# A change to a kernel

A Trainium2 kernel in raw Bass. Each change is traced through the code before it is run; then its result is given, and at the end why.

## The inputs

From the reference program:

~~~python
D_MODEL = 2048
BATCH = 1
SEQ = 256
DEPTH = 2
N_MIXERS = 4
EPS = 1e-6
SSM_D_INNER = 2 * D_MODEL
SSM_HEAD_DIM = 64
SSM_N_HEADS = SSM_D_INNER // SSM_HEAD_DIM
SSM_N_GROUPS = 8
SSM_HEADS_PER_GROUP = SSM_N_HEADS // SSM_N_GROUPS
SSM_D_STATE = 128
SSM_CONV = 4
SSM_CHUNK = 128
SSM_CONV_DIM = SSM_D_INNER + 2 * SSM_N_GROUPS * SSM_D_STATE
SSM_IN_DIM = SSM_D_INNER + SSM_CONV_DIM + SSM_N_HEADS
NSA_N_HEADS = 16
NSA_HEAD_DIM = D_MODEL // NSA_N_HEADS
NSA_KV_GROUPS = 4
NSA_HEADS_PER_GROUP = NSA_N_HEADS // NSA_KV_GROUPS
NSA_KV_DIM = NSA_KV_GROUPS * NSA_HEAD_DIM
NSA_CMP_STRIDE = 16
NSA_CMP_BLOCK = 2 * NSA_CMP_STRIDE
NSA_CMP_HIDDEN = 256
NSA_SEL_BLOCK = 64
NSA_TOP_N = 16
NSA_WINDOW = 512
NSA_Q_BLOCK = 32
NSA_IN_DIM = NSA_N_HEADS * NSA_HEAD_DIM + 6 * NSA_KV_DIM + 3 * NSA_N_HEADS
NSA_FORCE = 1e4
GDN_QK_HEADS = 16
GDN_V_HEADS = 32
GDN_HEAD_DIM = 128
GDN_KEY_DIM = GDN_QK_HEADS * GDN_HEAD_DIM
GDN_VAL_DIM = GDN_V_HEADS * GDN_HEAD_DIM
GDN_CONV = 4
~~~

The reference program's inputs, by name, type and shape:

~~~text
x: float32 [1, 256, 2048]
mix_norm: float32 [2, 2048]
ffn_norm: float32 [2, 2048]
ssm_w_in: float32 [1, 2048, 10304]
ssm_conv_w: float32 [1, 4, 6144]
ssm_conv_b: float32 [1, 6144]
ssm_dt_bias: float32 [1, 64]
ssm_a_log: float32 [1, 64]
ssm_d: float32 [1, 64]
ssm_norm: float32 [1, 4096]
ssm_w_out: float32 [1, 4096, 2048]
nsa_w_in: float32 [1, 2048, 5168]
nsa_q_norm: float32 [1, 128]
nsa_k_norm: float32 [1, 128]
nsa_cmp_pos: float32 [1, 32, 128]
nsa_cmp_k_w1: float32 [1, 4096, 256]
nsa_cmp_k_w2: float32 [1, 256, 128]
nsa_cmp_v_w1: float32 [1, 4096, 256]
nsa_cmp_v_w2: float32 [1, 256, 128]
nsa_w_out: float32 [1, 2048, 2048]
gdn_w_in: float32 [0, 2048, 12352]
gdn_conv_w: float32 [0, 4, 8192]
gdn_a_log: float32 [0, 32]
gdn_dt_bias: float32 [0, 32]
gdn_norm: float32 [0, 128]
gdn_w_out: float32 [0, 4096, 2048]
sgu_w_in: float32 [0, 2048, 8192]
sgu_norm: float32 [0, 4096]
sgu_w_s: float32 [0, 16, 128, 128]
sgu_b_s: float32 [0, 16, 128]
sgu_w_out: float32 [0, 4096, 2048]
ffn_w_gu: float32 [2, 2048, 11264]
ffn_conv_w: float32 [2, 3, 5632]
ffn_conv_b: float32 [2, 5632]
ffn_w_down: float32 [2, 5632, 2048]
~~~

## The kernel

This version passes the check below. Parts that the changes do not touch are left out, as marked.

~~~python
from contextlib import ExitStack
import numpy as np
import concourse.bass as bass
from concourse import mybir
P = 128
T = 256
L = 128
D_TILES = 2048 // P
RING = 4
UNIT = 8
WARM = 12
EPS = 1e-6
# ... lines 13 to 16 left out
HEADS = GROUPS * GH
S_TILES = XT_G * GROUPS
FFN_TILES = 5632 // P
KVG = 4
HPG = 4
NCMP = T // 16 - 1
CMP_L = 32
CMP_N = 2 * KVG * NCMP
KVS_ORDER = [0, 1, 2, 3, 8, 9, 10, 11, 4, 5, 6, 7, 12, 13, 14, 15]
CMP_GAPS = [3, 4, 5, 5, 6, 7, 8, 8, 9, 10, 11, 11, 12, 13, 14, 14]
FOLD_BANK = [2, 6]
# ... lines 28 to 33 stand in the diff
ALU = mybir.AluOpType
AX = mybir.AxisListType
X_PIECES = ((0, 4), (4, 8), (8, 12), (12, 14), (14, 16))
# ... lines 37 to 39 left out
CONST = {}
_at = 0
for _name, _n in (("mix_norm", 2 * D_TILES), ("ffn_norm", 2 * D_TILES), ("ssm_conv_w", 6 * GROUPS * 4),
# ... lines 43 to 48 left out
class Phase:
    def __init__(self, before, blocks, tiles, dram, first_tile=0, per_body=2, banks=None, together=1, first_banks=None):
        self.unit0 = before.unit0 + before.units if before else -PLAIN_UNITS
        self.tile0 = before.tile0 + before.tiles if before else 0
# ... lines 53 to 70 left out
class Woven(Phase):
# ... lines 72 to 74 left out
        self.order, at = [], 0
# ... lines 76 to 86 left out
    def source(self, v):
        k, c = self.order[v]
        n = UNIT * P
        if k is None:
            part = slice(c % 8 * n // 2, (c % 8 + 1) * n // 2)
            return self.inner[c // 8 * 2:c // 8 * 2 + 2, :, part].rearrange("m p n -> p m n")
        return self.dram[self.tile_order[k], :, c * n:(c + 1) * n]
def trunk(nc, x_in, consts_in, head_in, w_ssm_in, w_ssm_out, w_gu0, w_gu1, w_down0, w_down1, w_nsa_in,
# ... lines 95 to 111 left out
    with ctx:
        def sb(name, shape, dt=F32, on=None):
            return (on or ctx).enter_context(nc.sbuf_tensor(name, shape, dt))
        def sem(name):
            return ctx.enter_context(nc.semaphore(name))
# ... lines 117 to 122 left out
        ones = sb("ones", [P, P])
        ident = sb("ident", [P, P])
        eps = sb("eps", [P, 2])
# ... lines 126 to 128 left out
        psq = sb("psq", [P, T])
# ... lines 130 to 132 left out
        with ExitStack() as st:
            with ExitStack() as st2:
# ... lines 135 to 138 left out
                wdt = sb("wdt", [P, D_TILES, HEADS], F32, st2)
# ... lines 140 to 163 left out
        with ExitStack() as st:
            with ExitStack() as st2:
                cin = [sb(f"cin{i}", [P, CMP_L * CMP_N], F32R, st2) for i in range(2)]
            o_nsa = sb("o_nsa", [P, D_TILES, 2 * T], F32R, st)
            kv = sb("kv", [P, 24, T], F32, st)
            q = sb("q", [P, D_TILES, T], F32, st)
            chid = sb("chid", [P, 4, KVG * NCMP], F32, st)
            w2 = sb("w2", [P, 4, P], F32, st)
            kvt = sb("kvt", [P, KVG, 4, P], F32, st)
# ... lines 173 to 180 stand in the diff
            prc = sb("prc", [P, 3, 2, ROWS], F32, st)
            msk = sb("msk", [P, 3 * L], F32, st)
            mskc = sb("mskc", [P, 2, NCMP], F32, st)
# ... lines 184 to 186 left out
            cf = sb("cf", [P, HPG, 6], F32, st)
# ... lines 188 to 194 left out
            kdiag = q[:, 0:8].rearrange("p a t -> p (a t)").rearrange("p (n k) -> p n k", k=L)
            keys = [kc[:, 0:2, NCMP:], kc[:, 2:4, NCMP:], kv[:, 16:18], kv[:, 18:20]]
            krc = sb("krc", [P, KVG * NCMP], F32, st)
# ... lines 198 to 203 stand in the diff
            return ps[1 if is_body(G, KVG - 1) else 2][:, 480:480 + 2 * HPG]
        ps = [ctx.enter_context(nc.psum_tensor(f"ps{i}", [P, 2 * T], F32)) for i in range(4)]
        po = ctx.enter_context(nc.psum_tensor("po", [P, 2, 2 * T], F32))
# ... lines 207 to 209 left out
        def out_banks(G, h):
            return pq[:, :, 0:L] if is_body(G, KVG - 1) and h == HPG - 1 else po[:, :, h % 2 * L:(h % 2 + 1) * L]
# ... lines 212 to 224 left out
        ones_set, ident_set, eps_set = sem("ones_set"), sem("ident_set"), sem("eps_set")
# ... lines 226 to 250 left out
        h_formed, hid_rounded, hid_ready = sem("h_formed"), sem("hid_rounded"), sem("hid_ready")
        w2_landed, cin_formed, cin_rounded, cin_ready = sem("w2_landed"), sem("cin_formed"), sem("cin_rounded"), sem("cin_ready")
        chid_ready, cmp_copied, cmp_folded = sem("chid_ready"), sem("cmp_copied"), sem("cmp_folded")
# ... lines 254 to 259 stand in the diff
        gexp_ready, gsig_step, gt_done, gt_ready = sem("gexp_ready"), sem("gsig_step"), sem("gt_done"), sem("gt_ready")
        qsq_ready, qss_done, qstd_ready, rq_step = sem("qsq_ready"), sem("qss_done"), sem("qstd_ready"), sem("rq_step")
        kstd_turned, qstd_turned = sem("kstd_turned"), sem("qstd_turned")
        floor_set, mask_zero, mask_ready = sem("floor_set"), sem("mask_zero"), sem("mask_ready")
        cmp_masked, cmp_max = sem("cmp_masked"), sem("cmp_max")
        staged, scores_done, masked, nm_ready, exp_done = sem("staged"), sem("scores_done"), sem("masked"), sem("nm_ready"), sem("exp_done")
        den_step, cf_ready, probs_ready, turned_p, pt0_ready = sem("den_step"), sem("cf_ready"), sem("probs_ready"), sem("turned_p"), sem("pt0_ready")
        o_done, pt1_ready, o_rounded, o_ready = sem("o_done"), sem("pt1_ready"), sem("o_rounded"), sem("o_ready")
        def loop(eng, first, n, body):
# ... lines 269 to 272 left out
            elif n - first > 2:
# ... lines 274 to 283 left out
        XN_READY = [4, 4 + D_TILES, 4 + 2 * D_TILES, 4 + 3 * D_TILES]
        def norm_weight(n, m):
            at = CONST["ffn_norm" if n % 2 else "mix_norm"] + n // 2 * D_TILES
            return cst[:, bass.ds(m + at, 1)]
        def is_body(i, n):
            return isinstance(i, int) and i == n
        def slot_of(G, h):
            return (0, 2, 1, 0)[h] if is_body(G, KVG - 1) else h % 2
# ... lines 292 to 298 left out
        def _(sp):
# ... lines 300 to 329 left out
            sp.wait_ge(out_stored, 16 * D_TILES)
        @block.scalar
        def _(act):
            act.dma_start(cst[:, 0:D_TILES], consts_in[:, 0:D_TILES]).then_inc(gains_landed, 16)
            act.wait_ge(eps_set, 1)
            act.activation(rstd[:, 0:2], eps[:], ACT.Sqrt)
            def round_unit(c, n, i=0, step=0):
# ... lines 337 to 342 left out
                act.activation(w_hi[:, slot, 0:n * P], raw[:, slot, 0:n * P], ACT.Copy).then_inc(unit_rounded, 1)
            def take_cross(p, i, k, n=T):
# ... lines 345 to 349 left out
                act.activation(cross[:, (p.tile0 + k) % 2, 0:n], bank(p, i, k)[:, n:2 * n], ACT.Copy).then_inc(cross_copied, 1)
            def stream_std(n):
# ... lines 352 to 354 left out
                act.activation(rstd[:], total, ACT.Sqrt, scale=1.0 / (times * D_TILES * P), bias=eps[:, 0:1]).then_inc(std_ready, 1)
# ... lines 356 to 359 left out
            act.dma_start(cst[:, D_TILES:N_CONST], consts_in[:, D_TILES:N_CONST]).then_inc(consts_landed, 16)
            act.dma_start(hc[:], head_in).then_inc(consts_landed, 16)
            def first_high(k):
                act.wait_ge(xy_ready, k + 1)
                act.activation(xn[:, 4 * k:4 * k + 4, 0:T], xy[k][:], ACT.Copy).then_inc(xn_rounded, 1)
# ... lines 365 to 371 left out
            def dt_part(v):
                if v == 0:
                    act.wait_ge(dt_done, 1)
                    act.activation(dt_two[:], ps[4][:, 0:T], ACT.Copy).then_inc(dt_copied, 1)
# ... lines 376 to 383 left out
                elif v == 11:
                    act.wait_ge(cum_ready, 2)
                    act.activation(wcum[0:HEADS, 6], wcum[0:HEADS, 5], ACT.Copy, scale=-1.0).then_inc(ncum_ready, 1)
                    act.activation(wcum[0:HEADS, 7, 0], wcum[0:HEADS, 5, 0], ACT.Exp, scale=-1.0,
                                   bias=wcum[0:HEADS, 5, 0, L - 1:L]).then_inc(wend_ready, 1)
# ... lines 389 to 391 left out
            def conv_first(p, g, k, c):
# ... lines 393 to 395 left out
                act.activation(cv[:], xpad[:, 3:3 + T], ACT.Identity, scale=cst[:, bass.ds(n * 4 + (CONST["ssm_conv_w"] + 3), 1)],
                               bias=cst[:, bass.ds(n + CONST["ssm_conv_b"], 1)]).then_inc(conv_begun, 1)
# ... lines 398 to 470 left out
            def weighted(n, m, p):
                act.wait_ge(tile_out, p.tile0 + 1 + m)
                act.activation(xn[:, bass.ds(m, 1), 0:T], resid[:, bass.ds(m, 1)], ACT.Copy, scale=norm_weight(n, m)).then_inc(xn_rounded, 1)
# ... lines 474 to 489 left out
            def ffn(l, p_gu, p_down):
                def body(j, nxt):
                    jj = j + l * FFN_TILES
                    gate_at = 2 if is_body(j, 0) else 1
                    for v in range(4):
# ... lines 495 to 499 left out
                        if v == gate_at + 1:
                            act.wait_ge(tile_out, p_gu.tile0 + 1 + 2 * j)
                            act.wait_ge(gate_act, jj)
                            act.activation(gcv[:], gpad[:, 2:2 + T], ACT.Identity,
                                           scale=cst[:, bass.ds(j * 3 + (CONST["ffn_conv_w"] + 3 * l * FFN_TILES + 2), 1)],
                                           bias=cst[:, bass.ds(j + (CONST["ffn_conv_b"] + l * FFN_TILES), 1)]).then_inc(gconv_begun, 1)
# ... lines 506 to 509 left out
                        if v == 3:
                            take_cross(p_gu, j, 1)
                            act.wait_ge(h_formed, jj + 1)
                            act.activation(hid[:, bass.ds(j, 1), 0:T], up[:].rearrange("p (o t) -> p o t", o=1), ACT.Copy).then_inc(hid_rounded, 1)
# ... lines 514 to 531 left out
            def cin_round(i):
                act.wait_ge(cin_formed, i + 1)
                act.activation(cin[i][:, 0:CMP_L * CMP_N].rearrange("p (l n) -> p l n", l=CMP_L)[:, :, 0:KVG * NCMP],
                               cin_f[i].rearrange("p l g n -> p l (g n)"), ACT.Copy).then_inc(cin_rounded, 1)
# ... lines 536 to 539 left out
            def key_std():
                act.wait_ge(kss_done, 1)
                act.activation(ksq[0], ps[6][:], ACT.Sqrt, scale=1.0 / P, bias=eps[:, 0:1]).then_inc(kstd_ready, 1)
            def cmp_copy(i):
                act.wait_ge(unit_used, p.unit0 + p.inner_at[8 * i + 7] + 1)
                act.wait_ge(cin_ready, 2)
                act.activation(halves[i], ps[7][0:CMP_N, 0:T], ACT.Copy).then_inc(cmp_copied, 1)
# ... lines 547 to 550 left out
            def values_turned(g):
                act.wait_ge(vt_done, g + 1)
                act.activation(kvt[:, g].rearrange("p a d -> p (a d)"), ps[2 + g][:], ACT.Copy).then_inc(vt_ready, 1)
# ... lines 554 to 567 left out
            def exps(G, h):
                u = slot_of(G, h)
                act.wait_ge(nm_ready, G * HPG + (h + 1))
                for b in range(3):
                    for c in range(2):
                        rows = prc[:, u, c, 0:NCMP] if b == 0 else prs[u][:, b - 1, 0:L] if c == 0 else prs[u][:, b - 1, L:3 * L]
                        last = act.activation(rows, rows, ACT.Exp, scale=rq[:, c, h:h + 1],
                                              bias=nm[:, h, 2 * b + c:2 * b + c + 1], accum_out=den[:, h, 2 * b + c:2 * b + c + 1])
                last.then_inc(exp_done, 1)
# ... lines 577 to 583 stand in the diff
                               ACT.Copy).then_inc(o_rounded, 1)
# ... lines 585 to 616 stand in the diff
                    elif v == 1:
                        values_turned(1)
                        values_turned(2)
                    elif v == 2:
# ... lines 621 to 623 left out
                    elif v == 4:
                        act.wait_ge(kss_done, 2)
                        act.activation(krc[:], ps[6][:, P:P + KVG * NCMP], ACT.Sqrt, scale=1.0 / P,
                                       bias=eps[:, 0:1]).then_inc(kstd_ready, 1)
# ... lines 628 to 633 stand in the diff
                pt0_copy(G - 1, 3)
                exps(G, 1)
                o_round(G - 1, 3)
                late_round(0)
                pt0_copy(G, 0)
                exps(G, 2)
                pt0_copy(G, 1)
                o_round(G, 0)
                exps(G, 3)
                pt0_copy(G, 2)
                late_round(1)
                o_round(G, 1)
                late_round(2)
                pt0_copy(G, 3)
                o_round(G, 2)
                o_round(G, 3)
# ... lines 650 to 655 left out
        def _(pe):
            def gemm_unit(p, i, v, x, n=T):
# ... lines 658 to 661 left out
                before = p.bank_age
                if p.first_banks and is_body(i, 1):
                    pe.wait_ge(tile_out, p.tile0)
                elif cut == 0 and not (p.first_banks and is_body(i, 0)) and (not isinstance(i, int) or t + i * p.per_body >= before):
                    pe.wait_ge(tile_out, t - before + 1 + i * p.per_body)
                pe.wait_ge(unit_split, p.unit0 + v + 1 + i * p.body)
                blocks(acc, x, range(k0, k0 + p.sizes[v]), slot, p.blocks, n)
            def blocks(acc, x, kbs, slot, n_blocks, n=T, quarters=False, b0=0, last=True):
                for b, kb in enumerate(kbs, b0):
# ... lines 671 to 674 left out
                    mm = pe.matmul(acc[:, 0:2 * n], w_hi[:, slot, cols], x[:, kb, 0:2 * n], start=False, stop=(kb == n_blocks - 1),
                                   skip_group_check=True)
                if last:
                    mm.then_inc(unit_used, 1)
            def cmp_unit(p, v, u):
# ... lines 680 to 685 left out
                for b in range(4):
# ... lines 687 to 690 left out
                    mm = pe.matmul(acc, rows, lo, start=False, stop=(l == CMP_L - 1))
                mm.then_inc(unit_used, 1)
            def cmp_fold(i):
# ... lines 694 to 697 left out
                for f in range(2):
                    mm = pe.matmul(ps[FOLD_BANK[i]][:, f * KVG * NCMP:(f + 1) * KVG * NCMP], halves[i][:, f * P:(f + 1) * P],
                                   fold[0:CMP_N], start=True, stop=True)
                mm.then_inc(cmp_folded, 1)
            def stream_norm(n):
                pe.wait_ge(ssq_step, D_TILES * n)
                pe.matmul(ps[2][:, 0:T], ones[:], ssq[:], start=True, stop=True).then_inc(ssum_done, 1)
            def gemm_first(n, p):
                second = [c for k, c in p.plan(0)].index(1)
                for v in range(p.body):
                    if v == 0:
                        pe.wait_ge(xn_ready, XN_READY[n] - D_TILES // 2)
# ... lines 710 to 724 left out
            for c, (m0, m1) in enumerate(X_PIECES):
                pe.wait_ge(xsq_ready, c + 1)
                for m in range(m0, m1):
                    mm = pe.matmul(ps[2][m % 4 * ROWS:(m % 4 + 1) * ROWS, 0:T], ones[:, 0:ROWS], xsq[:, m], start=(m < 4), stop=(m >= D_TILES - 4))
                if c < 3:
                    constants(3)
            mm.then_inc(xss_summed, 1)
# ... lines 732 to 738 left out
            pe.matmul(ps[2][:, T:2 * T], ones[:], xss[:], start=True, stop=True).then_inc(ssum_done, 1)
            for kb in range(1, D_TILES):
                mm = plain_block(kb)
            mm.then_inc(tile0_done, 1)
            pe.wait_ge(wdt_landed, 16)
            for kb in range(D_TILES):
                mm = pe.matmul(ps[4][kb % 2 * HEADS:(kb % 2 + 1) * HEADS, 0:T], wdt[:, kb], xg[kb // 4][:, kb % 4],
                               start=(kb < 2), stop=(kb >= D_TILES - 2))
            mm.then_inc(dt_done, 1)
# ... lines 748 to 753 left out
            def turn_dt():
                pe.wait_ge(ncum_ready, 1)
                pe.wait_ge(wend_ready, 1)
                for a, src in enumerate((wcum[0:HEADS, 4, 0], wcum[0:HEADS, 4, 1], wcum[0:HEADS, 6, 0], wcum[0:HEADS, 6, 1],
                                         wcum[0:HEADS, 7, 0])):
                    mm = pe.transpose(ps[3][:, a * HEADS:(a + 1) * HEADS], src, ident[0:HEADS, 0:HEADS])
                mm.then_inc(tk_formed, 1)
            def scan_turn(g):
# ... lines 762 to 771 left out
                pe.transpose(ps[4][:, 2 * L:3 * L], bc[:, 0, 0:L], ident[:]).then_inc(turned, 1)
# ... lines 773 to 776 left out
            def scan_y(g):
# ... lines 778 to 780 left out
                for h in range(GH):
# ... lines 782 to 785 left out
                    mm = pe.matmul(y[:, L:T], xw[:, xh], cex[:, h], start=False, stop=True)
                mm.then_inc(y_done, 1)
            def scan_sumsq(g):
                pe.wait_ge(sq_summed, g + 1)
                pe.matmul(ps[4][:, 0:T], ones[:], xdt[:, 0, 0:T], start=True, stop=True).then_inc(gss_done, 1)
# ... lines 791 to 833 left out
            def key_sums():
                pe.wait_ge(ksq_ready, 4)
                for n in range(4):
                    mm = pe.matmul(ps[6][n * ROWS:(n + 1) * ROWS, :], ones[:, 0:ROWS], ksq[n], start=True, stop=True)
                mm.then_inc(kss_done, 1)
            def turn_key_roots():
                pe.wait_ge(kstd_ready, 1)
                for a in range(KVG):
                    mm = pe.matmul(ps[6][:, a * KVG:(a + 1) * KVG], ksq[0][:, a * L:(a + 1) * L], pick, start=True, stop=True)
                mm.then_inc(kstd_turned, 1)
            def key_scales():
                pe.wait_ge(kdiag_ready, 2)
                pe.wait_ge(chid_ready, 1)
                for n in range(4):
                    pe.matmul(ps[2 + n][:], ones[:], kdiag[:, 4 * n:4 * n + 4], start=True, stop=True).then_inc(kbc_done, 1)
            def turn_values(g):
                pe.wait_ge(tile_out, ph["kvs"].tile0 + 12 + g + 1)
                pe.wait_ge(k_ready, g + 1)
                for a in range(4):
                    tile = (12, 20)[a // 2] + g
                    mm = pe.transpose(ps[2 + g][:, a * P:(a + 1) * P], kv[:, tile, (a % 2) * L:(a % 2 + 1) * L], ident[:])
                mm.then_inc(vt_done, 1)
# ... lines 856 to 866 left out
            def compressed():
                pe.wait_ge(w2_landed, 16)
                pe.wait_ge(chid_ready, 2)
                for m in range(2):
                    mm = pe.matmul(ps[6][:, 0:KVG * NCMP], w2[:, m], chid[:, m], start=(m == 0), stop=(m == 1))
                mm.then_inc(kcmp_done, 1)
                for g in range(KVG):
                    for m in range(2):
                        mm = pe.matmul(ps[7][0:NCMP, g * P:(g + 1) * P], chid[:, 2 + m, g * NCMP:(g + 1) * NCMP], w2[:, 2 + m],
                                       start=(m == 0), stop=(m == 1))
                mm.then_inc(vcmp_done, 1)
            def turn_gates():
                pe.wait_ge(gexp_ready, 1)
                pe.wait_ge(vcmp_out, 1)
                for c in range(2):
                    mm = pe.transpose(ps[7][:, c * 48:(c + 1) * 48], gate[0:48, c * L:(c + 1) * L], ident[0:48, 0:48])
                mm.then_inc(gt_done, 1)
# ... lines 884 to 893 stand in the diff
                pe.wait_ge(masked, G * HPG + 1)
                pe.wait_ge(cmp_masked, G * HPG + 1)
                for c in range(2):
                    mm = pe.matmul(q_std_t(G)[:, c * HPG:(c + 1) * HPG], psq[:, c * L:(c + 1) * L], pick, start=True, stop=True)
                mm.then_inc(qstd_turned, 1)
            def scores(G, h):
                pe.wait_ge(masked, G * HPG + h)
                if h and not is_body(G, KVG - 1):
                    pe.wait_ge(rq_step, G + 1)
                pe.wait_ge(tile_out, ph["q"].tile0 + (h + 1) + G * HPG)
                n = NCMP + L
                pe.matmul(ps[2][:, 0:n], q_st[:, h, 0:L], kcf[:, bass.ds(G * (NCMP + T), n)], start=True, stop=True)
                pe.matmul(ps[2][:, n:n + NCMP + T], q_st[:, h, L:T], kcf[:, bass.ds(G * (NCMP + T), NCMP + T)], start=True, stop=True)
                pe.matmul(ps[3][:, 0:L], q_st[:, h, 0:L], kvf[:, bass.ds((G + 16) * T, L)], start=True, stop=True)
                mm = pe.matmul(ps[3][:, L:3 * L], q_st[:, h, L:T], kvf[:, bass.ds((G + 16) * T, T)], start=True, stop=True)
                mm.then_inc(scores_done, 1)
            def turn_probs(G, h):
                u = slot_of(G, h)
                pe.wait_ge(probs_ready, G * HPG + (h + 1))
                pe.wait_ge(pt0_ready, G * HPG + h)
                pe.wait_ge(pt1_ready, G * HPG + h)
                for b in range(2):
# ... lines 916 to 922 stand in the diff
                pe.wait_ge(staged, G + 1)
                pe.wait_ge(pt0_ready, G * HPG + (h + 1))
                pe.wait_ge(pt1_ready, G * HPG + (h + 1))
                if not isinstance(G, int) or 1 <= G * HPG + h < D_TILES - 1:
                    pe.wait_ge(o_ready, G * HPG + h)
                for b in range(2):
# ... lines 929 to 970 stand in the diff
                    elif v == 1:
                        turn_values(3)
                        compressed()
                    elif v == 3:
                        pe.wait_ge(ksq_ready, 5)
                        pe.matmul(ps[6][:, P:P + KVG * NCMP], ones[:], kcsq, start=True, stop=True).then_inc(kss_done, 1)
                    elif v == 5:
                        turn_gates()
            def next_unit(u):
                gemm_unit(ph["nsa_out"], 0, u, o_nsa)
            def half_unit(u, half):
                p = ph["nsa_out"]
                k, c = p.plan(0)[u]
                if not half:
                    pe.wait_ge(unit_split, p.unit0 + u + 1)
# ... lines 986 to 991 stand in the diff
                next_unit(0)
                outputs(G - 1, 2)
                query_sums(G)
                scores(G, 1)
                turn_query_roots(G)
                turn_probs(G - 1, 3)
                pe.wait_ge(rq_step, G + 1)
                next_unit(1)
                scores(G, 2)
                outputs(G - 1, 3)
                turn_probs(G, 0)
                scores(G, 3)
                turn_probs(G, 1)
                outputs(G, 0)
                pe.wait_ge(masked, D_TILES)
                next_unit(2)
                turn_probs(G, 2)
                outputs(G, 1)
                half_unit(3, 0)
                turn_probs(G, 3)
                outputs(G, 2)
                outputs(G, 3)
# ... lines 1014 to 1016 left out
            pe.wait_ge(o_ready, D_TILES)
            for v in range(RING, ph["nsa_out"].body):
                gemm_unit(ph["nsa_out"], 0, v, o_nsa)
            spacer(4, kv[:, 16])
            gemm(ph["nsa_out"], o_nsa, first=1)
            ffn(1, ph["gu1"], ph["down1"])
        @block.vector
        def _(dve):
            TT, TS, STT = dve.tensor_tensor, dve.tensor_scalar, dve.scalar_tensor_tensor
            def split_unit(c, n, i=0, step=0):
# ... lines 1027 to 1030 left out
                TT(w_lo[:, slot, 0:n * P], raw[:, slot, 0:n * P], w_hi[:, slot, 0:n * P].bitcast(F32), ALU.subtract).then_inc(unit_split, 1)
            def tile_sum(p, i, k, dst, n=T):
                dve.wait_ge(cross_copied, p.tile0 + k + 1 - PLAIN_TILES + i * p.per_body)
                summed = TT(dst, bank(p, i, k)[:, 0:n], cross[:, (p.tile0 + k) % 2, 0:n], ALU.add)
                if p.tile0 in SCALED:
                    summed.then_inc(raw_sum, 1)
                    dve.wait_ge(raw_sum, SCALED[p.tile0] + k + 1 + i * p.per_body)
                    TT(dst, dst, rstd[:] if len(dst.shape) == 2 else rstd[:].unsqueeze(1), ALU.mult).then_inc(tile_out, 1)
# ... lines 1039 to 1045 left out
            dve.memset(eps[:, 1:2], EPS * P).then_inc(eps_set, 1)
            dve.memset(xpad[:, 0:3], 0.0).then_inc(pad_set, 1)
            def scaled(k):
                TT(xy[k][:], xg[k][:], rstd[:].unsqueeze(1).broadcast_to([P, 4, T]), ALU.mult).then_inc(xy_ready, 1)
            def rest(k):
                dve.wait_ge(xn_rounded, k + 1)
                TT(xn[:, 4 * k:4 * k + 4, T:2 * T], xy[k][:], xn[:, 4 * k:4 * k + 4, 0:T].bitcast(F32), ALU.subtract).then_inc(xn_ready, 1)
# ... lines 1053 to 1088 left out
            def dt_part(v):
# ... lines 1090 to 1103 left out
                if v == 7:
                    dve.wait_ge(a_exp, 1)
                    link(TS(h[6], h[4], hc[:, 1:2], -1.0, ALU.mult, ALU.mult))
                    for c in range(2):
                        dve.tensor_tensor_scan(wcum[0:HEADS, 5, c], ones[0:HEADS, 0:L], wcum[0:HEADS, 6, c], 0.0,
                                               ALU.mult, ALU.add).then_inc(cum_ready, 1)
            def conv_pad(p, g, k):
                if is_body(g, 0) and k == 0:
                    dve.wait_ge(tile0_done, 1)
                    TT(xpad[:, 3:3 + T], bank(p, g, k)[:, 0:T], rstd[:], ALU.mult).then_inc(tile_out, 1)
# ... lines 1114 to 1224 left out
            def ffn(l, p_gu, p_down):
                dve.memset(gpad[:, 0:2], 0.0).then_inc(gpad_set, 1)
                dve.wait_ge(gpad_set, l + 1)
                def body(j, nxt):
                    jj = j + l * FFN_TILES
                    gate_at = 2 if is_body(j, 0) else 1
                    for v in range(4):
# ... lines 1232 to 1237 left out
                        if v == gate_at + 1:
                            dve.wait_ge(gconv_begun, jj + 1)
                            for a in (1, 0):
                                STT(gcv[:], gpad[:, a:a + T], cst[:, bass.ds(j * 3 + (CONST["ffn_conv_w"] + 3 * l * FFN_TILES + a), 1)],
                                    gcv[:], ALU.mult, ALU.add).then_inc(gtap, 1)
                                if a:
                                    dve.wait_ge(gtap, jj * 2 + 1)
                        if v == 3:
# ... lines 1246 to 1249 left out
                            TT(up[:], up[:], gact[:], ALU.mult).then_inc(h_formed, 1)
                            dve.wait_ge(hid_rounded, jj + 1)
                            row = hid[:, bass.ds(j, 1)].rearrange("p o t -> p (o t)")
                            TT(row[:, T:2 * T], up[:], row[:, 0:T].bitcast(F32), ALU.subtract).then_inc(hid_ready, 1)
# ... lines 1254 to 1268 left out
            TT(kqn[:], col("k_norm"), col("q_norm"), ALU.mult).then_inc(kqn_ready, 1)
# ... lines 1270 to 1278 left out
            def cin_rest(i):
# ... lines 1280 to 1282 left out
                TT(both[:, :, n:2 * n], cin_f[i].rearrange("p l g n -> p l (g n)"), both[:, :, 0:n].bitcast(F32), ALU.subtract).then_inc(cin_ready, 1)
            def norm_keys(n):
                dve.wait_ge(kqn_ready, 1)
                dve.wait_ge(kbc_done, n + 1)
                STT(keys[n], keys[n], kqn[:], ps[2 + n][:].rearrange("p (a t) -> p a t", a=2), ALU.mult, ALU.mult).then_inc(k_ready, 1)
# ... lines 1288 to 1291 left out
            def key_diagonals(half):
                a = slice(2 * KVG * half, 2 * KVG * (half + 1))
                TT(kdiag[:, a], ident[:].unsqueeze(1).broadcast_to([P, 2 * KVG, L]), krs[:, a].unsqueeze(2).broadcast_to([P, 2 * KVG, L]),
                   ALU.mult).then_inc(kdiag_ready, 1)
# ... lines 1296 to 1312 left out
            def mask(G, h):
                u = slot_of(G, h)
                dve.wait_ge(scores_done, G * HPG + (h + 1))
                if is_body(G, KVG - 1):
                    dve.wait_ge(turned_p, G * HPG - 1 + max(h - 1, 0))
                elif h or not is_body(G, 0):
                    dve.wait_ge(turned_p, G * HPG + (h - 1))
                TT(prc[:, u, :, 0:NCMP], ps[2][:, 0:2 * (NCMP + L)].rearrange("p (c n) -> p c n", c=2)[:, :, 0:NCMP], mskc[:], ALU.add).then_inc(cmp_masked, 1)
                for b in range(2):
                    for c, cut in enumerate((slice(0, L), slice(L, 3 * L))):
                        at = cut.start + (0 if b else (c + 1) * NCMP)
                        last = dve.tensor_tensor_reduce(prs[u][:, b, cut], ps[2 + b][:, at:at + (c + 1) * L], msk[:, cut], 1.0, NEG,
                                                        ALU.add, ALU.max, mx[:, h, 2 * b + 2 + c:2 * b + 3 + c])
                last.then_inc(masked, 1)
                dve.wait_ge(cmp_masked, G * HPG + (h + 1))
                dve.tensor_reduce(mx[:, h, 0:2], prc[:, u, :, 0:NCMP + 1], AX.X, ALU.max).then_inc(cmp_max, 1)
            def shift(G, h):
                dve.wait_ge(cmp_max, G * HPG + (h + 1))
                dve.wait_ge(masked, G * HPG + (h + 1))
                if h == 0:
                    dve.wait_ge(qstd_turned, G + 1)
                    dve.reciprocal(rq[:], q_std_t(G).rearrange("p (c h) -> p c h", c=2)).then_inc(rq_step, 1)
                dve.wait_ge(rq_step, G + 1)
                STT(nm[:, h].rearrange("p (b c) -> p b c", b=3), mx[:, h].rearrange("p (b c) -> p b c", b=3), -1.0,
                    rq[:, :, h:h + 1].rearrange("p c o -> p o c").broadcast_to([P, 3, 2]), ALU.mult, ALU.mult).then_inc(nm_ready, 1)
            def normalise(G, h):
                u = slot_of(G, h)
                H = G * HPG + h
                dve.wait_ge(exp_done, H + 1)
                TS(den[:, h], den[:, h], 1e-30, None, ALU.max).then_inc(den_step, 1)
                dve.wait_ge(den_step, H * 2 + 1)
                dve.reciprocal(den[:, h], den[:, h]).then_inc(den_step, 1)
                dve.wait_ge(den_step, H * 2 + 2)
                TT(cf[:, h].rearrange("p (b c) -> p b c", b=3), den[:, h].rearrange("p (b c) -> p b c", b=3),
                   gate_t[:].rearrange("p c (b h) -> p b c h", b=3)[:, :, :, bass.ds(H, 1)].rearrange("p b c o -> p b (c o)"),
# ... lines 1348 to 1356 stand in the diff
                dve.wait_ge(turned_p, G * HPG + (h + 1))
                dve.tensor_copy(pts[h % 2][:, 1, 0:3 * L], ps[7][:, 0:3 * L]).then_inc(pt1_ready, 1)
            def o_rest(G, h):
                dve.wait_ge(o_rounded, G * HPG + (h + 1))
# ... lines 1361 to 1389 stand in the diff
                    if v % 2 == 0:
                        heads(g, v)
                    split_unit(p.unit0 + RING + v, UNIT, g, p.body)
                    if v % 2:
                        if is_body(g, 0):
# ... lines 1395 to 1400 left out
                    if not is_body(g, 0):
                        continue
# ... lines 1403 to 1409 stand in the diff
                        dve.wait_ge(krs_ready, 2)
                        by_group = [a.rearrange("p (g n) -> p g n", g=KVG) for a in (ps[6][:, 0:KVG * NCMP], krc[:])]
                        STT(kc[:, :, 0:NCMP], by_group[0], kqn[:], by_group[1], ALU.mult, ALU.mult).then_inc(k_ready, 1)
                    elif v == 6:
                        dve.wait_ge(gt_done, 1)
                        TS(gate_t[:].rearrange("p c h -> p (c h)"), ps[7][:, 0:96], 1.0, None, ALU.add).then_inc(gsig_step, 1)
                        dve.wait_ge(gsig_step, 1)
                        dve.reciprocal(gate_t[:], gate_t[:]).then_inc(gt_ready, 1)
# ... lines 1418 to 1427 stand in the diff
                o_rest(G - 1, 2)
                mask(G, 1)
                shift(G, 1)
                pt1_copy(G - 1, 3)
                normalise(G, 0)
                mask(G, 2)
                shift(G, 2)
                normalise(G, 1)
                pt1_copy(G, 0)
                o_rest(G - 1, 3)
                mask(G, 3)
                shift(G, 3)
                pt1_copy(G, 1)
                normalise(G, 2)
                o_rest(G, 0)
                late_split(0)
                pt1_copy(G, 2)
                normalise(G, 3)
                o_rest(G, 1)
                late_split(1)
                pt1_copy(G, 3)
                late_split(2)
                o_rest(G, 2)
                o_rest(G, 3)
# ... lines 1452 to 1457 left out
        def _(pool):
            pool.memset(ones[:], 1.0).then_inc(ones_set, 1)
            pool.memset(ident[:], 0.0).then_inc(ident_zero, 1)
            pool.wait_ge(ident_zero, 1)
            pool.affine_select(out=ident[:], in_=ident[:], compare_op=ALU.not_equal, fill=1.0, base=0, pattern=[[-1, P]],
                               channel_multiplier=1).then_inc(ident_set, 1)
            def stream_squares(n, p):
                def ready(m):
                    pool.wait_ge(tile_out, p.tile0 + 1 + m)
                def add(m):
                    ready(m)
                    row = resid[:, bass.ds(m, 1)].rearrange("p o t -> p (o t)")
                    pool.wait_ge(ssq_step, D_TILES * (n - 1) + m)
                    pool.tensor_tensor(psq[:], row, row, ALU.mult).then_inc(sq_formed, 1)
                    pool.wait_ge(sq_formed, (D_TILES - 1) * (n - 1) + m)
                    pool.tensor_tensor(ssq[:], ssq[:], psq[:], ALU.add).then_inc(ssq_step, 1)
                ready(0)
                pool.tensor_tensor(ssq[:], resid[:, 0], resid[:, 0], ALU.mult).then_inc(ssq_step, 1)
# ... lines 1476 to 1486 left out
            def scan(g):
# ... lines 1488 to 1495 left out
                pool.tensor_tensor(yz[:], xf[:], cst[:, bass.ds(g * XT_G + CONST["ssm_d"], XT_G)].unsqueeze(2).broadcast_to([P, XT_G, T]),
                                   ALU.mult).then_inc(xd_ready, 1)
                def mask(c):
                    return pool.affine_select(out=wcum[:, :, c], in_=wcum[:, :, c], compare_op=ALU.is_ge, fill=NEG, base=0,
                                              pattern=[[0, GH], [1, L]], channel_multiplier=-1)
                mask(0)
                mask(1).then_inc(cum_masked, 1)
                pool.wait_ge(ecum_ready, g + 1)
                pool.tensor_tensor(cex[:], cex[:], bc[:, 1, L:T].unsqueeze(1).broadcast_to([P, GH, L]), ALU.mult).then_inc(cex_ready, 1)
# ... lines 1505 to 1524 left out
            def stage(G):
                pool.wait_ge(o_done, G * HPG)
                pool.tensor_copy(v_st, kvt[:, bass.ds(G, 1)].rearrange("p o a d -> p (o a d)"))
                pool.tensor_copy(vcs[:], vcn[:, bass.ds(G, 1)].rearrange("p o d -> p (o d)")).then_inc(staged, 1)
            def query_squares(g):
                for h in range(HPG):
# ... lines 1531 to 1541 stand in the diff
            with pool.Fori(2, KVG) as g:
                stage(g - 1)
                query_squares(g)
# ... lines 1545 to 1554 left out
def kernel(**inputs):
# ... lines 1556 to 1561 left out
    parts = [padded(w[:, dt_at:])]
    conv_tiles = []
    for g in range(GROUPS):
        xs = slice(x_at + g * XT_G * P, x_at + (g + 1) * XT_G * P)
        parts += [w[:, xs], w[:, b_at + g * P:b_at + (g + 1) * P], w[:, c_at + g * P:c_at + (g + 1) * P],
                  w[:, z_at + g * XT_G * P:z_at + (g + 1) * XT_G * P]]
        conv_tiles += [g * XT_G + t for t in range(XT_G)] + [S_TILES + g, S_TILES + GROUPS + g]
    ssm_in = blocks_of(np.concatenate(parts, axis=1))
    w = a["nsa_w_in"][0]
    nq = D_TILES * P
# ... lines 1572 to 1605 left out
~~~

## The check

Each version is built for the chip and then run in the instruction-level simulator with its race detector on. The run must end, and the outputs must be finite and agree with the reference within bounds. A version can fail by a data race, a semaphore race, a deadlock, NaN or inf, wrong values, a read of memory that it has not written, or a refusal by the build. The simulator fills memory that was never written with NaN and refuses most reads of bytes that still belong to an earlier tile. The race detector takes semaphore waits and drains, with what follows from them, as order. Queue order serves between TensorE's matmuls and transposes, except in the row-tile case below; on another engine it does not order a compute instruction's write after an earlier compute instruction's read, whatever the distance. It also counts as data races, when nothing orders them, two engines on one PSUM bank and 32-partition quadrant, reads included; two matmuls from different row tiles of one tiling mode into one bank and quadrant; and two Pool instructions in which different Q7 cores both read or both write the same 16 partitions, the cores being counted from each operand's start partition. A wait on an engine's compute instruction covers its earlier compute instructions. Most reads of SBUF or PSUM bytes last written under another tensor's name are refused, padding included.

## Change 1, to the kernel above

~~~diff
--- before.py
+++ after.py
@@ -28,6 +28,8 @@
 NEG = -1e30
 FLOOR = -1e20
 ROWS = 32
+HALF = 64
+STACK = 3 * NCMP
 F32 = mybir.dt.float32
 F32R = mybir.dt.float32r
 ACT = mybir.ActivationFunctionType
@@ -173,8 +175,9 @@
             gate = sb("gate", [P, T], F32, st)
             gate_t = sb("gate_t", [P, 2, 48], F32, st)
             kc = sb("kc", [P, KVG, NCMP + T], F32, st)
-            vcn = sb("vcn", [ROWS + NCMP, KVG, P], F32, st)
-            vcs = sb("vcs", [ROWS + NCMP, P], F32, st)
+            vcn = sb("vcn", [HALF + STACK, KVG, P], F32R, st)
+            vcs = sb("vcs", [HALF + STACK, P], F32R, st)
+            pcz = sb("pcz", [HALF + STACK, 2, L], F32R, st)
             rq = sb("rq", [P, 2, HPG], F32, st)
             kqn = sb("kqn", [P, 1], F32, st)
             pr2 = sb("pr2", [P, 2, 2, 3 * L], F32, st)
@@ -198,6 +201,8 @@
             q_st, qsq = q[:, 0:HPG], q[:, HPG:2 * HPG]
             prs = [pr2[:, 0], pr2[:, 1], q[:, 13:16].rearrange("p a t -> p (a t)").rearrange("p (b n) -> p b n", b=2)]
             pts = [kv[:, 8:12].rearrange("p (b a) t -> p b (a t)", b=2), q[:, 9:13].rearrange("p (b a) t -> p b (a t)", b=2)]
+            prq = [pts[u % 2][:, u // 2, 3 * L:4 * L].rearrange("p (c n) -> p c n", c=2) for u in range(3)]
+            vcl = o_nsa[0:NCMP, D_TILES - 1]
             v_st = kv[:, 6:8].rearrange("p a t -> p (a t)")
         pick = ident[:].rearrange("p (h r) -> p h r", r=ROWS)[:, :, 0]
         def q_std_t(G):
@@ -254,6 +259,7 @@
         fold_zero, fold_half, fold_set = sem("fold_zero"), sem("fold_half"), sem("fold_set")
         kcmp_done, vcmp_done, kcmp_out, vcmp_out = sem("kcmp_done"), sem("vcmp_done"), sem("kcmp_out"), sem("vcmp_out")
         vcmp_moved, vcn_zero = sem("vcmp_moved"), sem("vcn_zero")
+        vcmp_hi, cmp_hi = sem("vcmp_hi"), sem("cmp_hi")
         kdiag_ready, kbc_done = sem("kdiag_ready"), sem("kbc_done")
         ksq_ready, kss_done, kstd_ready, krs_ready, k_ready = sem("ksq_ready"), sem("kss_done"), sem("kstd_ready"), sem("krs_ready"), sem("k_ready")
         kqn_ready, vt_done, vt_ready = sem("kqn_ready"), sem("vt_done"), sem("vt_ready")
@@ -577,7 +583,7 @@
             def pt0_copy(G, h):
                 act.wait_ge(turned_p, G * HPG + (h + 1))
                 act.activation(pts[h % 2][:, 0, 0:3 * L], ps[6][:, 0:3 * L], ACT.Copy)
-                act.activation(pts[h % 2][0:ROWS + NCMP, 0, 3 * L:4 * L], ps[6][0:ROWS + NCMP, 3 * L:4 * L], ACT.Copy).then_inc(pt0_ready, 1)
+                act.activation(pcz[:, h % 2], ps[6][0:HALF + STACK, 3 * L:4 * L], ACT.Copy).then_inc(pt0_ready, 1)
             def o_round(G, h):
                 act.wait_ge(o_done, G * HPG + (h + 1))
                 act.activation(o_nsa[:, bass.ds(G * HPG + h, 1), 0:T].rearrange("p o (c l) -> p (o c) l", c=2), out_banks(G, h),
@@ -585,32 +591,29 @@
             def query_roots(G):
                 act.wait_ge(qss_done, G + 1)
                 act.wait_ge(qstd_turned, G)
-                act.activation(psq[:], ps[6][:, 0:T], ACT.Sqrt, bias=eps[:, 1:2]).then_inc(qstd_ready, 1)
-            def before(G, v):
-                if v == 1:
-                    o_round(G, 2)
-                    pt0_copy(G, 3)
-                if v == 3:
-                    o_round(G, 3)
+                act.activation(psq[:], ps[4][:, T:2 * T], ACT.Sqrt, bias=eps[:, 1:2]).then_inc(qstd_ready, 1)
             def attend(G, v):
-                if v == 0:
-                    query_roots(G)
-                if v >= 5 and v % 2:
-                    o_round(G, v // 2 - 2)
-                if v >= 3 and v % 2:
-                    pt0_copy(G, v // 2 - 1)
+                h = v // 2
+                earlier = (G, h - 2) if h >= 2 else None if is_body(G, 0) else (G - 1, h + 2)
+                if v % 2 == 0 and earlier:
+                    pt0_copy(*earlier)
                 if v % 2:
-                    exps(G, v // 2)
+                    if earlier:
+                        o_round(*earlier)
+                    exps(G, h)
             def q_body(g):
                 p = ph["q"]
                 for v in range(p.body):
+                    if not is_body(g, 0) and v % 2 == 0:
+                        attend(g - 1, v)
                     round_unit(p.unit0 + RING + v, UNIT, g, p.body)
                     if v % 2:
                         take_cross(p, g, v // 2)
                     if not is_body(g, 0):
-                        if not is_body(g, 1):
-                            before(g - 2, v)
-                        attend(g - 1, v)
+                        if v == 0:
+                            query_roots(g - 1)
+                        if v % 2:
+                            attend(g - 1, v)
                     elif v == 0:
                         cmp_silu(1)
                         values_turned(0)
@@ -628,6 +631,7 @@
             def late_round(u):
                 round_unit(ph["nsa_out"].unit0 + RING + u, UNIT)
             def last_heads(G):
+                pt0_copy(G - 1, 2)
                 o_round(G - 1, 2)
                 query_roots(G)
                 exps(G, 0)
@@ -884,10 +888,10 @@
             kvf, kcf = kv[:].rearrange("p a t -> p (a t)"), kc[:].rearrange("p g n -> p (g n)")
             def query_sums(G):
                 pe.wait_ge(qsq_ready, HPG * (G + 1))
-                if not is_body(G, 0):
-                    pe.wait_ge(pt0_ready, HPG * G - 1)
+                if is_body(G, 0):
+                    pe.wait_ge(vt_ready, KVG)
                 for h in range(HPG):
-                    mm = pe.matmul(ps[6][h * ROWS:(h + 1) * ROWS, 0:T], ones[:, 0:ROWS], qsq[:, h], start=True, stop=True)
+                    mm = pe.matmul(ps[4][h * ROWS:(h + 1) * ROWS, T:2 * T], ones[:, 0:ROWS], qsq[:, h], start=True, stop=True)
                 mm.then_inc(qss_done, 1)
             def turn_query_roots(G):
                 pe.wait_ge(qstd_ready, G + 1)
@@ -916,7 +920,7 @@
                     for a in range(3):
                         mm = pe.transpose(ps[6 + b][:, a * L:(a + 1) * L], prs[u][:, b, a * L:(a + 1) * L], ident[:])
                     if b == 0:
-                        pe.transpose(ps[6][0:ROWS + NCMP, 3 * L:4 * L], prc[:, u].rearrange("p c n -> p (c n)")[:, 0:ROWS + NCMP], ident[:])
+                        pe.transpose(ps[6][0:HALF + STACK, 3 * L:4 * L], prq[u].rearrange("p c n -> p (c n)")[:, 0:HALF + STACK], ident[:])
                 mm.then_inc(turned_p, 1)
             def outputs(G, h):
                 o, pth = out_banks(G, h), pts[h % 2]
@@ -929,42 +933,30 @@
                     for c, a, cut in ((0, 0, slice(0, L)), (1, 0, slice(L, T)), (1, 1, slice(T, 3 * L))):
                         pe.matmul(o[:, c], v_st[:, (2 * b + a) * P:(2 * b + a + 1) * P], pth[:, b, cut], start=(a + b == 0), stop=False)
                 for c in range(2):
-                    at = slice(c * ROWS, c * ROWS + NCMP)
-                    mm = pe.matmul(o[:, c], vcs[at], pth[at, 0, 3 * L:4 * L], start=False, stop=True)
+                    at = slice(c * HALF, c * HALF + STACK)
+                    mm = pe.matmul(o[:, c], vcs[at], pcz[at, h % 2], start=False, stop=True)
                 mm.then_inc(o_done, 1)
-            def before(G, v):
-                if v == 0:
-                    outputs(G, 2)
+            def attend(G, v):
+                h = v // 2
                 if v == 1:
-                    pe.wait_ge(qstd_ready, G + 2)
-                    turn_probs(G, 3)
-                if v == 3:
-                    outputs(G, 3)
-            def attend(G, v):
-                if v % 2 == 0:
-                    scores(G, v // 2)
+                    turn_query_roots(G)
+                if v % 2:
+                    return
+                earlier = (G, h - 2) if h >= 2 else None if is_body(G, 0) else (G - 1, h + 2)
+                if earlier:
+                    turn_probs(*earlier)
+                scores(G, h)
                 if v == 0:
                     query_sums(G)
-                if v >= 3 and v % 2:
-                    turn_probs(G, v // 2 - 1)
-                if v >= 4 and v % 2 == 0:
-                    outputs(G, v // 2 - 2)
+                if earlier:
+                    outputs(*earlier)
             def q_body(g):
                 if is_body(g, 1):
                     pe.wait_ge(k_ready, 5)
                 for v in range(ph["q"].body):
                     gemm_unit(ph["q"], g, v, xn)
                     if not is_body(g, 0):
-                        if v == 1:
-                            turn_query_roots(g - 1)
-                        if is_body(g, 1):
-                            attend(g - 1, v)
-                        elif v == 0:
-                            attend(g - 1, v)
-                            before(g - 2, v)
-                        else:
-                            before(g - 2, v)
-                            attend(g - 1, v)
+                        attend(g - 1, v)
                     elif v == 0:
                         turn_values(1)
                         turn_values(2)
@@ -986,6 +978,7 @@
                 blocks(bank(p, 0, k), o_nsa, range(c * UNIT + 4 * half, c * UNIT + 4 * half + 4), (p.unit0 + u) % RING, p.blocks,
                        b0=4 * half, last=half == 1)
             def last_heads(G):
+                turn_probs(G - 1, 2)
                 scores(G, 0)
                 pe.wait_ge(tile_out, ph["q"].tile0 + D_TILES - 1)
                 pe.wait_ge(o_ready, UNIT)
@@ -1348,9 +1341,15 @@
                    ALU.mult).then_inc(cf_ready, 1)
                 dve.wait_ge(cf_ready, H + 1)
                 by_c = cf[:, h].rearrange("p (b c) -> p b c", b=3)
-                TT(prc[:, u, :, 0:NCMP], prc[:, u, :, 0:NCMP], cf[:, h, 0:2].unsqueeze(2).broadcast_to([P, 2, NCMP]), ALU.mult)
+                parts = prq[u][:, :, 0:STACK].rearrange("p c (t n) -> p c t n", t=3)
+                TT(parts[:, :, 0:3:2].bitcast(F32R), prc[:, u, :, 0:NCMP].unsqueeze(2).broadcast_to([P, 2, 2, NCMP]),
+                   cf[:, h, 0:2].unsqueeze(2).unsqueeze(3).broadcast_to([P, 2, 2, NCMP]), ALU.mult).then_inc(cmp_hi, 1)
                 for c, cut in enumerate((slice(0, L), slice(L, 3 * L))):
                     rows = prs[u][:, :, cut]
+                    if c:
+                        dve.wait_ge(cmp_hi, H + 1)
+                        for d in range(2):
+                            STT(parts[:, d, 1], prc[:, u, d, 0:NCMP], cf[:, h, d:d + 1], parts[:, d, 0], ALU.mult, ALU.subtract)
                     last = TT(rows, rows, by_c[:, 1:3, c:c + 1].broadcast_to([P, 2, (c + 1) * L]), ALU.mult)
                 last.then_inc(probs_ready, 1)
             def pt1_copy(G, h):
@@ -1361,29 +1360,27 @@
                 row = o_nsa[:, bass.ds(G * HPG + h, 1)].rearrange("p o t -> p (o t)")
                 lo, hi = (row[:, a:a + T].rearrange("p (c l) -> p c l", c=2) for a in (T, 0))
                 TT(lo, out_banks(G, h), hi.bitcast(F32), ALU.subtract).then_inc(o_ready, 1)
-            def before(G, v):
-                if v == 0:
-                    normalise(G, 3)
-                if v == 1:
-                    o_rest(G, 2)
-                    pt1_copy(G, 3)
-                if v == 3:
-                    o_rest(G, 3)
             def attend(G, v):
-                if v >= 2 and v % 2 == 0:
-                    normalise(G, v // 2 - 1)
+                h = v // 2
+                earlier = (G, h - 2) if h >= 2 else None if is_body(G, 0) else (G - 1, h + 2)
                 if v % 2 == 0:
-                    mask(G, v // 2)
-                    shift(G, v // 2)
-                if v >= 5 and v % 2:
-                    o_rest(G, v // 2 - 2)
-                if v >= 3 and v % 2:
-                    pt1_copy(G, v // 2 - 1)
+                    if earlier:
+                        pt1_copy(*earlier)
+                    mask(G, h)
+                    if h:
+                        shift(G, h)
+                    elif earlier:
+                        normalise(G - 1, 3)
+                else:
+                    if h:
+                        normalise(G, h - 1)
+                    else:
+                        shift(G, 0)
+                    if earlier:
+                        o_rest(*earlier)
             def q_body(g):
                 def heads(g, v):
                     if not is_body(g, 0):
-                        if not is_body(g, 1):
-                            before(g - 2, v)
                         attend(g - 1, v)
                 p = ph["q"]
                 for v in range(p.body):
@@ -1403,7 +1400,10 @@
                     if v == 3:
                         dve.wait_ge(vcmp_done, 1)
                         dve.wait_ge(vcn_zero, 1)
-                        dve.tensor_copy(vcn[0:NCMP].rearrange("p g d -> p (g d)"), ps[7][0:NCMP, :]).then_inc(vcmp_out, 1)
+                        high = vcn[0:NCMP].rearrange("p g d -> p (g d)")
+                        dve.tensor_copy(high, ps[7][0:NCMP, :]).then_inc(vcmp_hi, 1)
+                        dve.wait_ge(vcmp_hi, 1)
+                        TT(vcl, ps[7][0:NCMP, :], high.bitcast(F32), ALU.subtract).then_inc(vcmp_out, 1)
                     elif v == 5:
                         dve.wait_ge(kstd_ready, 2)
                         dve.reciprocal(krc[:], krc[:]).then_inc(krs_ready, 1)
@@ -1418,10 +1418,13 @@
                         dve.wait_ge(mask_ready, 1)
                         dve.wait_ge(gt_ready, 1)
                         dve.memset(prc[:], FLOOR).then_inc(floor_set, 1)
-                        dve.wait_ge(floor_set, 1)
+                        for u in range(3):
+                            dve.memset(prq[u], 0.0).then_inc(floor_set, 1)
+                        dve.wait_ge(floor_set, 4)
             def late_split(u):
                 split_unit(ph["nsa_out"].unit0 + RING + u, UNIT)
             def last_heads(G):
+                pt1_copy(G - 1, 2)
                 mask(G, 0)
                 normalise(G - 1, 3)
                 shift(G, 0)
@@ -1531,11 +1534,12 @@
                     pool.wait_ge(tile_out, ph["q"].tile0 + (h + 1) + g * HPG)
                     pool.wait_ge(qss_done, g)
                     pool.tensor_tensor(qsq[:, h], q_st[:, h], q_st[:, h], ALU.mult).then_inc(qsq_ready, 1)
-            pool.memset(vcn[:], 0.0).then_inc(vcn_zero, 1)
+            pool.memset(vcn[:].bitcast(F32), 0.0).then_inc(vcn_zero, 1)
             query_squares(0)
             pool.wait_ge(vcmp_out, 1)
-            pool.dma_start(vcn[ROWS:ROWS + NCMP], vcn[0:NCMP]).then_inc(vcmp_moved, 16)
-            pool.wait_ge(vcmp_moved, 16)
+            for at, part in ((NCMP, vcn[0:NCMP]), (2 * NCMP, vcl.rearrange("p (g d) -> p g d", g=KVG)), (HALF, vcn[0:NCMP]), (HALF + NCMP, vcn[0:NCMP]), (HALF + 2 * NCMP, vcl.rearrange("p (g d) -> p g d", g=KVG))):
+                pool.dma_start(vcn[at:at + NCMP], part).then_inc(vcmp_moved, 16)
+            pool.wait_ge(vcmp_moved, 5 * 16)
             pool.wait_ge(vt_ready, 4)
             stage(0)
             query_squares(1)
~~~

### Trace

1. The hunks, in order.
- Constants: `HALF = 64`, `STACK = 3 * NCMP` = 45.
- `vcn`, `vcs` become F32R on 109 partitions; new `pcz` [109, 2, 128] F32R.
- `prq[u]` views columns 3L:4L of `pts[u % 2][:, u // 2]` as [P, 2, 64]; `vcl` views `o_nsa[0:15, 15]`.
- New semaphores `vcmp_hi`, `cmp_hi`.
- ACT: `pt0_copy` writes `pcz`; `query_roots` reads `ps[4][:, T:2T]`; `attend` and `q_body` reordered; `last_heads` gains `pt0_copy(G-1, 2)`.
- PE: `query_sums` writes `ps[4]` with a new wait; the transpose reads `prq`; the closing matmuls of `outputs` read partitions 0:45 and 64:109; `attend` reordered; `last_heads` gains `turn_probs(G-1, 2)`.
- DVE: `normalise` writes three parts into `prq`; `attend` reordered; high/low split of the compressed values; `prq` memsets; `last_heads` gains `pt1_copy(G-1, 2)`.
- Pool: `vcn` memset through a bitcast; five DMAs.

2. Arithmetic of the stack. `parts` holds hi, lo, hi at columns 0, 15, 30. `vcn` holds high at 0 and 15, low at 30, and the same at 64, 79, 94. The sum is hi·high + lo·high + hi·low, the intended split product. The flat transpose source takes columns 0:109: c=0 at 0:64, c=1 at 64:109. Columns 45:64 are zeroed by `dve.memset(prq[u], 0.0)`; `floor_set` counts 1 + 3 = 4. `vcmp_moved` reaches 5·16 = 80, and only the full count is waited for.

3. Row tiles in `outputs`. The b loop writes `o[:, 0]` and `o[:, 1]` with 128-row matmuls. The closing pair contracts 45 rows from partition 0 into `o[:, 0]` and from partition 64 into `o[:, 1]`. The Trainium skill, page "PSUM — Partial Sum Buffer", warns that different row tiles may not write one bank at once. `po` is [P, 2, 2T] fp32, so index c steps 512 values, one 2 KiB bank: the two go to different banks. The shape of `pq` is left out.

4. Semaphore counts, with H = 4G + h. In bodies g = 1..3 (G = 0..2), `earlier` at v = 0, 2, 4, 6 is H−2, so heads 0..9 get `turn_probs`, `pt0_copy`, `pt1_copy`, `outputs`, `o_round`, `o_rest`. Head 10 = (2, 2) is turned and copied by the three added lines in `last_heads`; 11..15 follow there. `normalise`: (G,0..2) at v = 3, 5, 7, (G−1,3) at v = 0; head 11 in `last_heads`. Each head appears once, in order.

5. Deadlock in a middle trip, G = 1. PE v=0: `turn_probs(0,2)` needs `probs_ready` ≥ 3, raised at v=7 of the previous body. `scores(1,0)` needs `masked` ≥ 4. DVE v=0: `pt1_copy`, `mask(1,0)` needing `turned_p` ≥ 3, then `normalise(0,3)` needing `exps(0,3)`, issued by ACT at v=7 earlier. v=1: `turn_query_roots` needs `qstd_ready` from ACT v=0 and `masked` ≥ 5; `shift(1,0)` follows; `exps(1,0)` follows `nm_ready`. v=2: `turn_probs(0,3)` needs `probs_ready` ≥ 4, given at v=0; `scores(1,1)` needs `rq_step` ≥ 2, given at v=1. No cycle appears.

6. `ps[4]`, second half. Who used that bank earlier? `key_scales`/`norm_keys(2)` and `turn_values(2)`/`values_turned(2)`. `turn_values` waits `k_ready`; `query_sums(0)` waits `vt_ready` ≥ 4, closing the ACT read. For G ≥ 1 the earlier reader is `query_roots(G-1)`; PE passed `qstd_ready` ≥ G in `turn_query_roots(G-1)`. In `last_heads`, `turn_query_roots(2)` ran in body 3. Which banks phases `q` and `nsa_out` use is left out, and so is whether `pq` or `po` overlaps `ps[4]`.

7. `ps[6]` after the removed waits. `pt0_ready` in `query_sums` and `qstd_ready` in `before` guarded the query sums in `ps[6]`, which have moved. Now only `turn_probs` writes it, waiting `pt0_ready` ≥ H. Its first write, head 0, follows `probs_ready` ≥ 1, from DVE after its v=5 reads of `ps[6]`; ACT's v=4 read is covered through `kstd_ready` 2.

8. `pcz[:, h % 2]` and `pts`. `pt0_copy(H)` overwrites what `outputs(H-2)` read. It waits `turned_p` ≥ H+1; PE issues `outputs(H-2)` at the previous even v, before `turn_probs(H)`, and a wait covers earlier PE instructions. Last group: `outputs(2,2)` precedes `turn_probs(2,3)`, `outputs(2,3)` precedes `turn_probs(3,0)`, `outputs(3,0)` precedes `turn_probs(3,2)`, `outputs(3,1)` precedes `turn_probs(3,3)`. Ordered.

9. `prq[u]` write against the earlier transpose. `normalise(H)` follows `mask(H)`, which waited `turned_p` ≥ H−1, covering head H−2 in the same slot. Last group, slots 0,2,1,0: head 12 waits 11, covering head 10; head 14 (slot 1) waits 12, covering head 11; head 15 waits 13, covering head 12. Slot 2 sits in `pts[0][:, 1, 3L:4L]`, untouched by `pt1_copy`. The memsets hit `kv[:, 9]`, `kv[:, 11]`, `q[:, 10]`, the last of which phase q could fill only if it wrote beyond `q_st`; `kdiag` spans `q[:, 0:8]`. Any other readers of `kv[:, 8:12]` would be in the lines left out.

10. `prc` is now read, not written, by `normalise`. The STTs read `prc[:, u]` and wait `cmp_hi` for `parts[:, d, 0]`. The next writer is `mask(H+2)` on DVE, which waits `turned_p` ≥ H+1; that turn waited `probs_ready` ≥ H+1, raised by the last TT after the STTs. The write-after-read is closed through PE. Last group: head 15's slot 0 through `turned_p` ≥ 13 likewise.

11. `vcl` in `o_nsa` tile 15. `o_nsa` shares its stack with `cin`: `st2` closes first, so `o_nsa` likely reuses the bytes of `cin[0]`. Each `cin` is 32·120·4 = 15,360 bytes; tile 15 starts at 15·2048 = 30,720, exactly past both, 2·15,360 = 30,720. No overlap with them. The cmp units also finished in the kvs phase, before `compressed()`. The DMAs read `vcl` after `vcmp_out`; the later write by `o_round(3,3)` follows `o_done`, `staged`, and Pool's wait on 80.

12. Operand legality. The DMAs are F32R to F32R from GpSimd; the Trainium skill, page "DMA: Bandwidth & Descriptors", says a float32r destination always casts and needs that queue, which holds here. Destinations 15:30, 30:45, 64:109 are disjoint from source 0:15; the memset is ordered by `vcn_zero`, then `vcmp_out`. `vcmp_out` still covers both `ps[7]` reads before `turn_gates`. `stage` copies `vcn` to `vcs` on Pool from partition 0 on both sides, after the DMA waits. The F32R matmul operands `vcs` and `pcz` are produced as F32R. The four-dimensional TT has three free dims. Mixing fp32 and F32R matmuls in one accumulation group, and F32R with a 45-row tile: the Trainium skill does not say. Growth is about 1 KiB per partition.

13. Weighing. Every printed access traced has an ordering wait, counts agree, and the sum is right. The riskiest new access is `query_sums` writing `ps[4]`, closed for G = 0 by `pe.wait_ge(vt_ready, KVG)` and later by `qstd_ready`. Residual risks are a bank shared with an unprinted phase and a build refusal of the F32R operands. The forecast is a pass.

Verdict before the run: it passes the check (chance of passing: 62 in 100).

### Result

The version failed with a data race.

~~~text
PsumBankConflict: PSUM bank conflict (core 0): PE WRITE(po) and the earlier Activation READ(po) both use PSUM bank 4, partitions 0-31, and nothing orders them: the earlier instruction is Activation instruction #1348 and engine PE is only synchronized with Activation instructions through #1347.
Prior Instruction I-3355 : ACT Activation wait:S[o_done]>=2 out=[dt.float32r@o_nsa_set+512:[[8192, 128], [1, 256]]] in=[dt.float32@po_set+128:[[1024, 128], [512, 2], [1, 128]], 0, 1, 0] func=ActivationFunctionType.Copy  update:S[o_rounded]++1
Current Instruction I-8837 :  PE Matmult wait:S[qsq_ready]>=R[PE_tmp_8766] out=[dt.float32@po_set+256:[[1024, 32], [1, 256]]] in=[dt.float32@q_set+1024:[[4096, 128], [1, 256]], dt.float32@ones_set:[[128, 128], [1, 32]]] start_tensor_calc=True stop_tensor_calc=True tile_size=(128, 32) tile_position=(0, 0) 
~~~

## Trying a fix

The current instruction is `query_sums(1)`, h = 0: input `q_set+1024` is `qsq[:, 0]` and output `po_set+256` is `ps[4][:, T:2 * T]`, so `ps[4]` is `po[:, 0]`. The prior instruction is `o_round(0, 1)`: `o_done` >= 2, `po_set+128`, ACT #1348; PE is synchronized only through #1347. The columns differ, the bank does not. The change's move of the sums set this off. One `o_ready` wait is not enough: `outputs(G - 1, 2)` follows before `qstd_ready`, and in `last_heads` `outputs(2, 2)` precedes `query_sums(3)`. Bank 6 serves: DVE does not read it once the heads start, and PE passes `qstd_ready` in `turn_query_roots` before the next `turn_probs`. It needs `pt0_ready` >= 4G - 1 back, covering `pt0_copy(G - 1, 2)`.

~~~diff
--- before.py
+++ after.py
@@ -592,5 +592,5 @@
                 act.wait_ge(qss_done, G + 1)
                 act.wait_ge(qstd_turned, G)
-                act.activation(psq[:], ps[4][:, T:2 * T], ACT.Sqrt, bias=eps[:, 1:2]).then_inc(qstd_ready, 1)
+                act.activation(psq[:], ps[6][:, 0:T], ACT.Sqrt, bias=eps[:, 1:2]).then_inc(qstd_ready, 1)
             def attend(G, v):
                 h = v // 2
@@ -889,8 +889,8 @@
             def query_sums(G):
                 pe.wait_ge(qsq_ready, HPG * (G + 1))
-                if is_body(G, 0):
-                    pe.wait_ge(vt_ready, KVG)
+                if not is_body(G, 0):
+                    pe.wait_ge(pt0_ready, HPG * G - 1)
                 for h in range(HPG):
-                    mm = pe.matmul(ps[4][h * ROWS:(h + 1) * ROWS, T:2 * T], ones[:, 0:ROWS], qsq[:, h], start=True, stop=True)
+                    mm = pe.matmul(ps[6][h * ROWS:(h + 1) * ROWS, 0:T], ones[:, 0:ROWS], qsq[:, h], start=True, stop=True)
                 mm.then_inc(qss_done, 1)
             def turn_query_roots(G):
~~~

Bank 4 keeps only the head outputs, guarded by `o_ready`. In bank 6 the sums follow the copy of head 4G - 2, and `turn_probs(G - 1, 3)` follows `qstd_ready` in the middle bodies and in `last_heads`. ACT issues that copy before `query_roots`, so the restored wait closes no cycle; for G = 0 `k_ready` 5 covers the DVE read. Later heads of the new schedule have not run yet, so a hidden second fault is the main risk. Chance of passing: 77 in 100.

The patched version passed the check.

The run confirms that with the sums back in `ps[6]` behind `pt0_ready` no conflict is left; the patched version was not run on a chip. It cures the fault, giving up the move to `ps[4]`, so the sums wait for a copy again. "DVE does not read it once the heads start" is false: `o_rest(3, 3)` reads `pq`, likely banks 6 and 7. With one `o_ready` wait before the sums, `query_roots` and `o_rest` could not read bank 4 together: `o_rest(G - 1, 2)` follows `shift(G, 0)` on DVE, whose `qstd_turned` wait covers `query_roots(G)`.

## Why change 1 failed

The deciding rule comes from the message and from the Trainium skill, "PSUM — Partial Sum Buffer": two engines must not use one bank and quadrant at once, even on disjoint columns. In the original kernel the sums went to `ps[6]`, so writes to `po` stayed behind the `o_ready` wait in `outputs`. On a chip an overlap raises `PSUM_COLLISION` and can corrupt the read (not run).

The trace in hindsight. Step 6 went wrong: "For G ≥ 1 the earlier reader is `query_roots(G-1)`", and it set aside "whether `pq` or `po` overlaps `ps[4]`". It assumed that bank had no other user during attention.

The aliasing line is left out, but a bank count points to it. `ps` is built over `range(4)`, `po` follows with two banks, and indices up to `ps[7]` are used, out of 8 banks. During attention `ps[2]` and `ps[3]` hold scores, and `ps[6]` and `ps[7]` hold transposes. With `po` declared straight after the first four, it is all but certainly `ps[4]` and `ps[5]`. Step 3 had already found one bank per `c`. Listing `o_round`, `o_rest` and `outputs` as users of bank 4 would have shown no `o_ready` wait between the latest reads and `query_sums`.

The same count makes `pq` likely banks 6 and 7, so step 7's "Now only `turn_probs` writes it" misses `outputs(3, 3)`, which follows the last `pt0_ready` and `pt1_ready` waits.

Step 13's "Every printed access traced has an ordering wait" rests on step 6 and fails with it. So does its claim that the `ps[4]` write is closed "later by `qstd_ready`". Step 8 slipped in "at the previous even v": `outputs(H-2)` is issued two even v before `turn_probs(H)`, and the order it derives still holds.

To carry over. When a change moves a matmul output into spare columns of a PSUM bank, count the 8 banks to find which named tensor shares that bank. Then check for a wait between the new write, its reader and every other engine's access to that bank and quadrant, disjoint columns included.
